# A change to a kernel

A Trainium2 kernel in Tile. Each change is traced through the code before it is run; then its result is given, and at the end why.

## The inputs

From the reference program:

~~~python
D_MODEL = 1024
BATCH = 1
SEQ = 1024
DEPTH = 1
GRID_W = 64
CTX_LEN = 256
EPS = 1e-6
RG_WIDTH = D_MODEL
RG_BLOCKS = 16
RG_BLOCK = RG_WIDTH // RG_BLOCKS
RG_C = 8.0
CONV_W = 4
CONV_PAD_LEFT = 2
ML_WIDTH = D_MODEL
ML_HEADS = 4
ML_HEAD_DIM = ML_WIDTH // ML_HEADS
ML_QKV_BLOCK = 4
ML_CHUNK = 64
N_IN = 2 * RG_WIDTH + 2 * ML_WIDTH + 2 * D_MODEL
D_FF = int(math.ceil(8 * D_MODEL / 3 / 256)) * 256
kernel_name = "hybrid_rglru_mlstm_dit_block"
~~~

The reference program's inputs, by name, type and shape:

~~~text
x: float32 [1, 1024, 1024]
c: float32 [1, 1024]
ctx: float32 [1, 256, 1024]
c_ctx: float32 [1024]
w_mod: float32 [1, 1024, 6144]
b_mod: float32 [1, 6144]
norm1_g: float32 [1, 1024]
norm2_g: float32 [1, 1024]
w_in: float32 [1, 1024, 6144]
rg_conv_w: float32 [1, 4, 1024]
rg_conv_b: float32 [1, 1024]
rg_wa: float32 [1, 2, 16, 64, 64]
rg_ba: float32 [1, 2, 1024]
rg_wx: float32 [1, 2, 16, 64, 64]
rg_bx: float32 [1, 2, 1024]
rg_lambda: float32 [1, 2, 1024]
ml_conv_w: float32 [1, 4, 1024]
ml_conv_b: float32 [1, 1024]
ml_wq: float32 [1, 256, 4, 4]
ml_wk: float32 [1, 256, 4, 4]
ml_wv: float32 [1, 256, 4, 4]
ml_wi: float32 [1, 2, 3072, 4]
ml_bi: float32 [1, 2, 4]
ml_wf: float32 [1, 2, 3072, 4]
ml_bf: float32 [1, 2, 4]
ml_norm_g: float32 [1, 1024]
ml_skip: float32 [1, 1024]
w_branch_rg: float32 [1, 1024, 1024]
w_branch_ml: float32 [1, 1024, 1024]
w_out: float32 [1, 1024, 1024]
w_ffn_in: float32 [1, 1024, 5632]
w_ffn_out: float32 [1, 2816, 1024]
final_norm_g: float32 [1024]
~~~

## The kernel

This version passes the check below. Parts that the changes do not touch are left out, as marked.

~~~python
from contextlib import ExitStack
import concourse.bass as bass
import concourse.tile as tile
from concourse import mybir
from concourse._compat import with_exitstack
F32 = mybir.dt.float32
F32R = mybir.dt.float32r
AF = mybir.ActivationFunctionType
ALU = mybir.AluOpType
PSUM = bass.MemoryType.PSUM
DRAM = bass.MemoryType.DRAM
D = 1024
T = 1024
TC = 256
KT = 8
EPS = 1e-6
NFF = 22
LP = 1284
XL = 1287
LAT = 259
NH = 4
NEG = -1e30
AHEAD = 3
EARLY = 8
KEEP = 4
MPP = 4
ENG4 = {mybir.EngineType.PE, mybir.EngineType.Activation, mybir.EngineType.DVE, mybir.EngineType.Pool}
VEC = {}
# ... lines 29 to 33 left out
NVEC = _o
@with_exitstack
def hybrid_block(ctx, tc, xT, ctxT, vec, gbias, wmod, wmt, win, wbr, wbm, wo, wfi, wfo, qkvt, wif, rgw,
                 ident_d, masks_d, sel_d, gsel_d, outT, dbg=None):
    nc = tc.nc
    def pool(name, bufs=1, space=None):
        kw = {} if space is None else {"space": space}
        if space is not DRAM:
            kw["reuse_waits"] = "tile"
        return tc.tile_pool(name=name, bufs=bufs, **kw)
    cp = ctx.enter_context(pool("const"))
    wp = ctx.enter_context(pool("wts"))
    ap = ctx.enter_context(pool("acts"))
    dp = ctx.enter_context(pool("dram", space=DRAM))
    vt = cp.tile([128, NVEC], F32, name="vt")
    nc.sync.dma_start(vt, vec)
    def V(name, i=0, n=1):
        o = VEC[name][0] + i
        return vt[:, o:o + n]
    ident = cp.tile([128, 128], F32, name="ident")
    sel = cp.tile([128, 2], F32, name="sel")
    ones = cp.tile([128, 128], F32, name="ones")
    nc.gpsimd.memset(ones, 1.0)
    modc = cp.tile([128, 48, 2], F32, name="modc")
    a1 = cp.tile([128, KT, 2], F32, name="a1")
    a2 = cp.tile([128, KT], F32, name="a2")
    g1q = cp.tile([128, KT], F32, name="g1q")
    g2h = cp.tile([128, KT], F32, name="g2h")
    s2 = cp.tile([128, KT, 32], F32, name="s2")
    sp = cp.tile([128, 16], F32, name="sp")
    nsp = cp.tile([128, 16], F32, name="nsp")
    skh = cp.tile([128, KT], F32, name="skh")
    s_xm = dp.tile([KT, 128, LP], F32, name="s_xm")
    s_G = dp.tile([128, KT, 128], F32, name="s_G")
    s_v = dp.tile([KT, 128, 10, 128], F32, name="s_v")
    s_y = dp.tile([2, KT, 128, T], F32, name="s_y")
    s_g = dp.tile([2, KT, 128, T], F32, name="s_g")
    s_xs = dp.tile([KT, 128, T], F32, name="s_xs")
    s_h = dp.tile([NFF, 128, T], F32, name="s_h")
    s_e = dp.tile([EARLY, 2, 128, 512], F32, name="s_e")
    s_s = dp.tile([1, T], F32, name="s_s")
    s_row = dp.tile([2, 2, 10, NH, 128], F32, name="s_row")
    def load_split(src, pl=None, tag="w", bufs=2, late=False):
        pl = wp if pl is None else pl
        r = wp.tile([128, KT, 128], F32, tag="wr", name="wr", bufs=3)
        nc.sync.dma_start(r, src)
        h = pl.tile([128, KT, 128], F32R, tag=tag + "h", name="wh", bufs=bufs)
        nc.gpsimd.tensor_scalar(h, r, 1.0, 0.0, op0=ALU.mult, op1=ALU.add)
        l = pl.tile([128, KT, 128], F32R, tag=tag + "l", name="wl", bufs=bufs)
        def low():
            nc.vector.tensor_tensor(l, r, h.bitcast(F32), op=ALU.subtract)
        if late:
            return h, l, low, r
        low()
        return h, l
    def gemm(w, movs, ks=range(KT), k0=0, k1=KT - 1):
        wh, wl = w[:2]
        for k in ks:
            f, e = k == k0, k == k1
            for o, h, l in movs:
                nc.tensor.matmul(o, lhsT=wh[:, k], rhs=h(k), start=f, stop=False)
            for o, h, l in movs:
                nc.tensor.matmul(o, lhsT=wh[:, k], rhs=l(k), start=False, stop=False)
            for o, h, l in movs:
                nc.tensor.matmul(o, lhsT=wl[:, k], rhs=h(k), start=False, stop=e)
    def at(h, k, sl):
        return h[k][:, sl] if isinstance(h, list) else h[:, k, sl]
    sls = [slice(0, 512), slice(512, 1024)]
    def halves(ps, h, l):
        return [(ps[:, t], (lambda k, t=t: at(h, k, sls[t])), (lambda k, t=t: at(l, k, sls[t]))) for t in range(2)]
    def act_pool():
        return (ap.tile([128, KT, T], F32R, tag="ah", name="ah"), ap.tile([128, KT, T], F32R, tag="al", name="al"))
    def rstd_cols(pool_, v, n, tag):
        P = v.shape[0]
        y = pool_.tile([P, n], F32, tag=tag + "y", name="ry")
        u = pool_.tile([P, n], F32, tag=tag + "u", name="ru")
        nc.scalar.activation(u, v, AF.Sqrt)
        nc.vector.reciprocal(y, u)
        nc.vector.tensor_tensor(u, y, y, op=ALU.mult)
        nc.vector.tensor_tensor(u, u, v, op=ALU.mult)
        nc.vector.tensor_scalar(u, u, -0.5, 1.5, op0=ALU.mult, op1=ALU.add)
        nc.vector.tensor_tensor(y, y, u, op=ALU.mult)
        return y
    def rms_cols(pool_, pc, acc, n):
        for c in range(n):
            nc.tensor.matmul(pc[:, c:c + 1], lhsT=acc[:, c * 128:(c + 1) * 128], rhs=ones[:, 0:1], start=True, stop=True)
        v = pool_.tile([128, n], F32, tag="rmsv", name="rmsv")
        nc.vector.tensor_scalar(v, pc[:, 0:n], 1.0 / D, EPS, op0=ALU.mult, op1=ALU.add)
        return rstd_cols(pool_, v, n, "rms")
    def bcast_col(pool_, y, out):
        dg = pool_.tile([128, 128], F32, tag="dg", name="dg", bufs=4)
        nc.vector.tensor_scalar(dg, ident, y, None, op0=ALU.mult)
        nc.tensor.matmul(out, lhsT=ones, rhs=dg, start=True, stop=True)
    def rms_bcast(pool_, pp, ctag, acc, n, outs):
        y = rms_cols(pool_, pp.tile([128, 512], F32, tag=ctag, name="prms"), acc, n)
        for c in range(n):
            bcast_col(pool_, y[:, c:c + 1], outs(c))
    def log1p_exp_neg(pool_, ab, tag):
        P, n = ab.shape
        d = pool_.tile([P, n], F32, tag=tag + "d", name="lpd")
        l = pool_.tile([P, n], F32, tag=tag + "l", name="lpl")
        z = pool_.tile([P, n], F32, tag=tag + "z", name="lpz")
# ... lines 136 to 146 left out
    def modulate(pool_, x_k, m, a, sh, rb, h, l, tag, n):
        tmp = pool_.tile([128, n], F32, tag=tag, name="mtmp", bufs=2)
        nc.vector.scalar_tensor_tensor(tmp, x_k, a, rb, op0=ALU.mult, op1=ALU.mult)
        nc.scalar.activation(h, tmp, AF.Identity, bias=sh)
        nc.vector.scalar_tensor_tensor(l, tmp, sh, h.bitcast(F32), op0=ALU.add, op1=ALU.subtract)
    def conv(y, X, cw, cb, m):
        nc.vector.tensor_scalar(y, X[:, 0:LP], V(cw, m), V(cb, m), op0=ALU.mult, op1=ALU.add)
        for j in range(1, 4):
            nc.vector.scalar_tensor_tensor(y, X[:, j:j + LP], V(cw, 8 * j + m), y, op0=ALU.mult, op1=ALU.add)
    def conv_pads(X):
        nc.gpsimd.memset(X[:, 0:2], 0.0)
        nc.gpsimd.memset(X[:, 258:261], 0.0)
        nc.gpsimd.memset(X[:, 1285:1287], 0.0)
    uh, ul = act_pool()
    midp = tc.tile_pool(name="mid", bufs=1)
    mid = midp.__enter__()
    cols = mid.tile([128, 3, 128], F32, name="cols")
    decs = mid.tile([128, 128], F32, name="decs")
    ucp = tc.tile_pool(name="uc", bufs=1)
    uc = ucp.__enter__()
    ch = uc.tile([128, KT, TC], F32R, name="ch")
    cl = uc.tile([128, KT, TC], F32R, name="cl")
    wfp = tc.tile_pool(name="wf", bufs=1, side="right", reuse_waits="tile")
    wf_ = wfp.__enter__()
    with ExitStack() as es:
        es0 = ExitStack()
        pg_ = es0.enter_context(pool("p0g", bufs=3, space=PSUM))
        ps_ = es0.enter_context(pool("p0s", bufs=2, space=PSUM))
        xpp = tc.tile_pool(name="xp", bufs=3, reuse_waits="tile")
        xp = xpp.__enter__()
        def new_x():
            X = xp.tile([128, XL], F32, tag="X", name="X")
            conv_pads(X)
            return X
        def put_latent(X, pg):
            Xv = X[:, 261:1285].rearrange("p (w r) -> p w r", r=16)
            for t in range(2):
                nc.scalar.activation(Xv[:, :, 8 * t:8 * t + 8], pg[:, t].rearrange("p (r w) -> p w r", r=8), AF.Copy)
        with pool("p0") as p0:
            nc.sync.dma_start(sel, sel_d)
            nc.sync.dma_start(ident, ident_d)
            t = p0.tile([128, 16], F32, name="sil")
# ... lines 189 to 194 left out
            ab = p0.tile([128, 16], F32, name="lamab")
            nc.scalar.activation(ab, lam, AF.Abs)
            log1p_exp_neg(p0, ab, "lam")
            nc.vector.tensor_scalar(sp, lam, -1.0, 0.0, op0=ALU.mult, op1=ALU.max)
            nc.vector.tensor_tensor(sp, sp, ab, op=ALU.add)
            nc.vector.tensor_scalar(sp, sp, 8.0, None, op0=ALU.mult)
            nc.vector.tensor_scalar(nsp, sp, -1.0, None, op0=ALU.mult)
            nc.vector.tensor_scalar(skh, V("skip", 0, 8), 0.5, None, op0=ALU.mult)
            x_sb, c_sb = {}, {}
            def load_mod(*idx):
                for i in idx:
                    wms[i] = p0.tile([128, KT, 128], F32, tag="wm", name="wm", bufs=4)
                    nc.sync.dma_start(wms[i], wmod[i])
            def load_x(k):
                x_sb[k] = p0.tile([128, T], F32, tag="x", name="x", bufs=5)
                nc.sync.dma_start(x_sb[k], xT[:, k])
            def load_c():
                for j in range(2):
                    t_ = p0.tile([128, KT, 128], F32, tag="wm", name="wm", bufs=4).rearrange("p (a b) c -> p a (b c)", b=2)
                    nc.sync.dma_start(t_, ctxT[:, 4 * j:4 * j + 4])
                    for k in range(4):
                        c_sb[4 * j + k] = t_[:, k]
            accl, sqx = [p0.tile([128, T], F32, name=n) for n in ("accl", "sqx")]
            accc = p0.tile([128, TC], F32, name="accc")
            rb = p0.tile([128, T], F32, name="rb")
            shw = p0.tile([128, 3], F32, name="shw")
            wms = {}
            load_mod(8, 9)
            load_x(0)
            wfirst = [load_split(win[16], wf_, "f", late=True)]
            load_mod(10, 11)
            load_x(1)
            wfirst.append(load_split(win[17], wf_, "f", late=True))
            load_x(2)
            psms = {}
            def mod_a(*idx):
                psb = ps_.tile([128, 512], F32, tag="s", name="psmod")
                for i, ix in enumerate(idx):
                    r = wms[ix]
                    for k in range(KT):
                        q = k % 4
                        nc.tensor.matmul(psb[32 * q:32 * q + 32, 128 * i:128 * i + 128], lhsT=s2[:, k], rhs=r[:, k],
                                         start=k < 4, stop=k >= 4, tile_position=(0, 32 * q))
                mo = p0.tile([128, 512], F32, tag="mo", name="mo", bufs=2)
                nc.scalar.activation(mo[:, 0:128 * len(idx)], psb[:, 0:128 * len(idx)], AF.Copy)
                psms[idx] = mo
            def mod_b(*idx):
                mo, n, i0 = psms[idx], len(idx), idx[0]
                psm = ps_.tile([128, 512], F32, tag="s", name="psm")
                for i in range(n):
                    nc.tensor.matmul(psm[:, 2 * i:2 * i + 2], lhsT=mo[:, 128 * i:128 * i + 128], rhs=sel, start=True, stop=True)
                nc.vector.tensor_tensor(modc[:, i0:i0 + n], psm[:, 0:2 * n].rearrange("p (k c) -> p k c", c=2),
                                        V("b_mod", i0, n).unsqueeze(2).to_broadcast([128, n, 2]), op=ALU.add)
                if i0 >= 8:
                    k = i0 - 8
                    nc.vector.scalar_tensor_tensor(a1[:, k:k + n], modc[:, i0:i0 + n], 1.0,
                                                   V("n1g", k, n).unsqueeze(2).to_broadcast([128, n, 2]), op0=ALU.add, op1=ALU.mult)
            def ctx_sums():
                for k in range(KT):
                    if k == 0:
                        nc.scalar.activation(accc, c_sb[0], AF.Square)
                    else:
                        sq = p0.tile([128, TC], F32, tag="sqc", name="sqc", bufs=2)
                        nc.scalar.activation(sq, c_sb[k], AF.Square)
                        nc.gpsimd.tensor_tensor(accc, accc, sq, op=ALU.add)
            KB = (4, 5, 6, 7, 3, 0, 1, 2)
            def part(k, *ms):
                for m in ms:
                    gemm(wfirst[m], halves(pgs[m], uh, ul), [k], *((0, 7), (0, 7), (3, 2), (KB[0], KB[-1]))[m])
            def un_h(k):
                nc.scalar.activation(uh[:, k], x_sb[k], AF.Copy, scale=a1[:, k, 0:1])
            def un_lo(k):
                nc.vector.scalar_tensor_tensor(ul[:, k], x_sb[k], a1[:, k, 0:1], uh[:, k].bitcast(F32), op0=ALU.mult, op1=ALU.subtract)
            def un_sq(k):
                sq = accl if k == 0 else (rb, sqx)[k % 2]
                nc.scalar.activation(sq, x_sb[k], AF.Square)
                if k:
                    nc.vector.tensor_tensor(accl, accl, sq, op=ALU.add)
            def normed(k):
                nc.vector.scalar_tensor_tensor(x_sb[k], x_sb[k], a1[:, k, 0:1], rb, op0=ALU.mult, op1=ALU.mult)
                nc.scalar.activation(uh[:, k], x_sb[k], AF.Identity, bias=modc[:, k, 0:1])
            def normed_low(k):
                h, l = uh[:, k].bitcast(F32), ul[:, k]
                nc.vector.scalar_tensor_tensor(l, x_sb[k], modc[:, k, 0:1], h, op0=ALU.add, op1=ALU.subtract)
            with tc.manual_schedule(engines=ENG4):
                pgs = [pg_.tile([128, 2, 512], F32, tag="g", name="pg") for _ in range(3)]
# ... lines 281 to 283 left out
                load_x(3)
                wfirst.append(load_split(win[18], late=True))
                load_x(4)
                un_h(0)
                wfirst[0][2]()
                un_lo(0)
                mod_a(10, 11)
                load_mod(14, 15)
                un_h(1)
                un_lo(1)
                wfirst[1][2]()
                un_sq(0)
                load_x(5)
                mod_b(10, 11)
                part(0, 0, 1)
                un_h(2)
                un_lo(2)
                un_sq(1)
                load_x(6)
                part(1, 0, 1)
                mod_a(12, 13)
                un_h(3)
                un_lo(3)
                wfirst[2][2]()
                un_sq(2)
                load_x(7)
                part(2, 0, 1)
                mod_b(12, 13)
                load_mod(4, 5, 6, 7)
                un_h(4)
                un_lo(4)
                part(3, 0, 1)
                mod_a(14, 15)
                un_sq(3)
# ... lines 318 to 320 left out
                un_sq(4)
                part(3, 2)
                part(4, 0, 1)
                un_h(6)
                un_lo(6)
                un_sq(5)
                load_mod(0, 1, 2, 3)
                part(4, 2)
                un_h(7)
                un_lo(7)
                un_sq(6)
                un_sq(7)
                part(5, 0, 1)
                yr = rms_cols(p0, ps_.tile([128, 512], F32, tag="s", name="prms"), accl, 8)
                part(5, 2)
                mod_a(4, 5, 6, 7)
                part(6, 0)
                rbl = []
                for j in range(2):
                    rbl.append(ps_.tile([128, 512], F32, tag="s", name="rbl"))
                    for c in range(4):
                        bcast_col(p0, yr[:, 4 * j + c:4 * j + c + 1], rbl[j][:, c * 128:c * 128 + 128])
                    nc.scalar.activation(rb[:, sls[j]], rbl[j], AF.Copy)
                part(6, 1, 2)
                mod_b(4, 5, 6, 7)
                part(7, 0, 1, 2)
                normed(4)
                normed(5)
                normed_low(4)
                load_x(0)
                mod_a(0, 1, 2, 3)
                load_c()
                part(0, 2)
                mod_b(0, 1, 2, 3)
                xs = [new_x() for _ in range(3)]
                normed(6)
                normed_low(5)
                load_x(1)
                put_latent(xs[0], pgs[0])
                part(1, 2)
                normed(7)
                normed_low(6)
                load_x(2)
                put_latent(xs[1], pgs[1])
                psh = ps_.tile([128, 512], F32, tag="s", name="psh")
                def psh_mm(m):
                    for kk in range(KT):
                        nc.tensor.matmul(psh[:, m:m + 1], lhsT=wfirst[m][3][:, kk], rhs=modc[:, kk, 0:1], start=kk == 0, stop=kk == KT - 1)
                psh_mm(0)
                part(2, 2)
                wfirst.append(load_split(win[19], late=True))
                normed(3)
                normed_low(7)
                put_latent(xs[2], pgs[2])
                wfirst[3][2]()
                es0.close()
                pg_ = es.enter_context(pool("p1g", bufs=2, space=PSUM))
                ps_ = es.enter_context(pool("p1s", bufs=3, space=PSUM))
                pc_ = es.enter_context(pool("p1p", bufs=1, space=PSUM))
                pgs.append(pg_.tile([128, 2, 512], F32, tag="g", name="pg"))
                ctx_sums()
                for i, k in enumerate(KB):
                    if 5 <= i + 2 < KT:
                        normed(KB[i + 2])
                    if 4 <= i + 1 < KT:
                        normed_low(KB[i + 1])
                    part(k, 3)
                    if i < 2:
                        psh_mm(i + 1)
                    if i == 2:
                        nc.vector.tensor_copy(shw, psh[:, 0:3])
                    if i == 3:
                        yc = rms_cols(p0, pc_.tile([128, 512], F32, tag="c", name="prms"), accc, 2)
                    if i == 5:
                        rbc = ps_.tile([128, 512], F32, tag="s", name="rbc")
                        for c in range(2):
                            bcast_col(p0, yc[:, c:c + 1], rbc[:, c * 128:c * 128 + 128])
                    if i in (0, 2, 4):
                        m = i // 2
                        X = xs[m]
                        xv = X[:, 261:1285].rearrange("p (w r) -> p w r", r=16)
                        nc.gpsimd.tensor_tensor(xv, xv, rb.rearrange("p (r w) -> p w r", r=16), op=ALU.mult)
                    if i in (3, 5, 7):
                        m = (i - 3) // 2
                        X = xs[m]
                        nc.scalar.activation(X[:, 261:1285], X[:, 261:1285], AF.Identity, bias=shw[:, m:m + 1])
                for k in range(KT):
                    nc.vector.scalar_tensor_tensor(c_sb[k], c_sb[k], a1[:, k, 1:2], rbc[:, 0:TC], op0=ALU.mult, op1=ALU.mult)
                    nc.scalar.activation(ch[:, k], c_sb[k], AF.Identity, bias=modc[:, k, 1:2])
                for k in range(KT):
                    nc.vector.scalar_tensor_tensor(cl[:, k], c_sb[k], modc[:, k, 1:2], ch[:, k].bitcast(F32), op0=ALU.add, op1=ALU.subtract)
            pgs = pgs[3:]
        with pool("p1") as p1:
            qvp = tc.tile_pool(name="qv", bufs=1, side="right", reuse_waits="tile")
            qv = qvp.__enter__()
            qk = qv.tile([128, 3, KT, 128], F32, name="qk")
            wi = qv.tile([128, 3, KT, 32], F32, name="wi")
            G = qv.tile([128, KT, 128], F32, name="G")
            wv = p1.tile([128, KT, 128], F32, name="wv")
            M = p1.tile([128, KT, 2, 32], F32, name="M")
            gacc = p1.tile([128, LP], F32, name="gacc")
            gs = p1.tile([128, 16], F32, name="gsel")
            gb = p1.tile([128, 2], F32, name="gb")
# ... lines 424 to 429 left out
            def small_mats():
                nc.vector.tensor_scalar(wi[:, 1], wi[:, 1], 1.0 / 16.0, None, op0=ALU.mult)
                for m in range(KT):
                    ps = ps_.tile([128, 512], F32, tag="s", name="psG")
                    nc.tensor.matmul(ps[:, 0:128], lhsT=qk[:, 0, m], rhs=qk[:, 1, m], start=True, stop=True)
                    nc.tensor.matmul(ps[:, 128:160], lhsT=qk[:, 0, m], rhs=wi[:, 0, m], start=True, stop=False)
                    nc.tensor.matmul(ps[:, 128:160], lhsT=qk[:, 1, m], rhs=wi[:, 1, m], start=False, stop=True)
                    nc.tensor.matmul(ps[:, 160:192], lhsT=qk[:, 2, m], rhs=wi[:, 2, m], start=True, stop=True)
                    nc.vector.tensor_copy(G[:, m], ps[:, 0:128])
                    nc.vector.tensor_scalar(M[:, m, 0], ps[:, 128:160], 0.5, None, op0=ALU.mult)
                    nc.vector.tensor_copy(M[:, m, 1], ps[:, 160:192])
            pcs = []
            def latent(m):
                wfirst.append(load_split(win[16 + m]))
                pgs.append(pg_.tile([128, 2, 512], F32, tag="g", name="pg"))
                gemm(wfirst[m], halves(pgs[-1], uh, ul))
            def context(m):
                pcs.append(pc_.tile([128, 512], F32, tag="c", name="pc"))
                gemm(wfirst[m], [(pcs[-1][:, 0:TC], lambda k: ch[:, k], lambda k: cl[:, k])])
            small_mats()
            nc.gpsimd.dma_start(s_G, G)
            qvp.__exit__(None, None, None)
            context(0)
            for m in range(KT):
                if m < 3:
                    X = xs[m]
                else:
                    X = new_x()
                    put_latent(X, pgs.pop(0))
                nc.scalar.activation(X[:, 2:258], pcs.pop(0)[:, 0:TC], AF.Copy)
                if m == 1:
                    wfp.__exit__(None, None, None)
# ... lines 462 to 465 left out
                y = p1.tile([128, LP], F32, tag="cy", name="cy", bufs=1)
                conv(y, X, "mlcw", "mlcb", m)
                xm = p1.tile([128, LP], F32, tag="xm", name="xm", bufs=3)
# ... lines 469 to 471 left out
                vs = p1.tile([128, 10, 128], F32, tag="vs", name="vs", bufs=2)
                for c0 in (0, 4, 8):
                    n = min(4, 10 - c0)
                    pv = ps_.tile([128, 512], F32, tag="s", name="pv")
                    for c in range(c0, c0 + n):
                        o = 2 + c * 128 if c < 2 else 261 + (c - 2) * 128
                        nc.tensor.matmul(pv[:, (c - c0) * 128:(c - c0 + 1) * 128], lhsT=X[:, o:o + 128], rhs=wv[:, m],
                                         start=True, stop=True)
                    nc.scalar.activation(vs[:, c0:c0 + n], pv[:, 0:n * 128], AF.Copy)
                nc.gpsimd.dma_start(s_v[m], vs)
                if m % 2 == 0:
                    prev = (X, xm)
                else:
                    for a, b in ((0, 512), (512, 1024), (1024, LP)):
                        ps = ps_.tile([128, 512], F32, tag="s", name="pgt")
                        srcs = ((m - 1, 0, prev[1], 0), (m - 1, 1, prev[0], 2), (m, 0, xm, 0), (m, 1, X, 2))
                        for q, (mm, j, s, o) in enumerate(srcs):
                            nc.tensor.matmul(ps[32 * q:32 * q + 32, 0:b - a], lhsT=M[:, mm, j], rhs=s[:, a + o:b + o],
                                             start=True, stop=True, tile_position=(0, 32 * q))
                        if m == 1:
                            nc.vector.tensor_copy(gacc[:, a:b], ps[:, 0:b - a])
                        else:
                            nc.vector.tensor_tensor(gacc[:, a:b], gacc[:, a:b], ps[:, 0:b - a], op=ALU.add)
            def tok(c):
                return c * 128 + (0 if c < 2 else LAT - 256)
            rwp = tc.tile_pool(name="rows", bufs=1, side="right", reuse_waits="tile")
            rw_ = rwp.__enter__()
            def rt(nm, n=128):
                return rw_.tile([128, n], F32, name=nm)
            pgr = ps_.tile([128, 512], F32, tag="s", name="pgr")
            for c in range(10):
                nc.tensor.matmul(pgr[:, 16 * c:16 * c + 16], lhsT=gacc[:, tok(c):tok(c) + 128], rhs=gs, start=True, stop=True)
            gcol = rw_.tile([128, 2, 2, 64], F32, name="gcol")
            nc.gpsimd.memset(gcol, 0.0)
# ... lines 506 to 508 left out
            pr = ps_.tile([128, 512], F32, tag="s", name="prow")
            LI, LF, ab = rt("LI"), rt("LF"), rt("ab")
            for j, dst in ((0, LI), (1, LF)):
                nc.tensor.transpose(pr[:, 128 * j:128 * j + 128], gcol[:, j].rearrange("p d x -> p (d x)"), ident)
                nc.scalar.activation(dst, pr[:, 128 * j:128 * j + 128], AF.Identity, bias=gb[:, j:j + 1])
            nc.vector.scalar_tensor_tensor(ab, LF, -1.0, LF, op0=ALU.mult, op1=ALU.max)
            log1p_exp_neg(rw_, ab, "lf")
# ... lines 516 to 525 left out
            pe = ps_.tile([128, 512], F32, tag="s", name="pend")
            er = rw_.tile([1, 4, 128], F32, name="er")
# ... lines 528 to 531 left out
            for h in range(NH):
                for o, st, i0 in ((slice(h, 40, 4), None, 0.0), (slice(68 + h, 63, -4), None, 0.0),
                                  (slice(100 + h, 71, -4), 64 + h, None)):
                    init = i0 if st is None else er[:, 2, st:st + 1]
                    nc.vector.tensor_tensor_scan(er[:, 2, o], er[:, 0, o], er[:, 1, o], init, op0=ALU.add, op1=ALU.max)
            for o, i0, n in ((4, 0, 36), (64, 68, 4), (100, 64, 4), (72, 76, 28)):
# ... lines 538 to 544 left out
            for p_, o in ((lo, 127), (hi, 0)):
                nc.vector.tensor_copy(ae[p_], A[p_, o:o + 1])
            nc.scalar.activation(si, A, AF.Exp, bias=mp)
            nc.scalar.activation(ws, LI, AF.Exp, bias=ae)
            nc.scalar.activation(mm, mm, AF.Exp, scale=-1.0)
            nc.scalar.activation(ae, ae, AF.Exp, bias=mp)
            for d in range(2):
                for j, t in enumerate((A, si)):
                    nc.sync.dma_start(s_row[j, d].rearrange("c h t -> (c h) t"), t[64 * d:64 * d + 40])
            dg = rt("dgd")
            nc.vector.tensor_scalar(dg, ident, ae, None, op0=ALU.mult)
            pk = ps_.tile([128, 512], F32, tag="s", name="pcol")
            for j, t in enumerate((LI, ws, mm)):
                nc.tensor.transpose(pk[:, 128 * j:128 * j + 128], t, ident)
            nc.tensor.matmul(pk[:, 384:512], lhsT=ones, rhs=dg, start=True, stop=True)
            nc.vector.tensor_copy(cols, pk[:, 0:384].rearrange("p (a b) -> p a b", a=3))
            nc.vector.tensor_copy(decs, pk[:, 384:512])
# ... lines 562 to 565 left out
    def side_gemm(mi):
        w = load_split(win[mi])
        pg = pg_.tile([128, 2, 512], F32, tag="g", name="pg")
        gemm(w, halves(pg, uh, ul))
        return pg
    def side_tanh(pg, t):
        nc.scalar.activation(t, pg.rearrange("p a b -> p (a b)"), AF.Tanh, scale=0.5)
        return t
    def side_store(j, m, pg, t):
        nc.gpsimd.dma_start(s_g[j, m], side_tanh(pg, t))
    sides = [(j, m) for j in range(2) for m in range(KT)]
    with pool("p2") as p2, pool("p2c", bufs=1, space=PSUM) as pc_:
        def rg_in(m):
            w = load_split(win[m])
            pg = pg_.tile([128, 2, 512], F32, tag="g", name="pg")
            pc = pc_.tile([128, 512], F32, tag="c", name="pc")
            gemm(w, halves(pg, uh, ul) + [(pc[:, 0:TC], lambda k: ch[:, k], lambda k: cl[:, k])])
            X = p2.tile([128, XL], F32, tag="X", name="X", bufs=3)
            conv_pads(X)
            nc.scalar.activation(X[:, 2:258], pc[:, 0:TC], AF.Copy)
            nc.scalar.activation(X[:, 261:1285], pg.rearrange("p a b -> p (a b)"), AF.Copy)
            xc = p2.tile([128, LP], F32, tag="xc", name="xc", bufs=2)
            conv(xc, X, "rgcw", "rgcb", m)
            return xc
        def rg_xsplit(xc):
            xh = p2.tile([128, LP], F32R, tag="xh", name="xh", bufs=2)
            xl = p2.tile([128, LP], F32R, tag="X", name="xl", bufs=3)
            nc.scalar.activation(xh, xc, AF.Identity)
            nc.vector.tensor_tensor(xl, xc, xh.bitcast(F32), op=ALU.subtract)
            return xh, xl
        def rg_weights(m):
            rw = wp.tile([128, KT, 128], F32, tag="wr", name="rw", bufs=3)[:, 0:4]
            nc.sync.dma_start(rw, rgw[:, m])
            rh = p2.tile([128, 4, 128], F32R, tag="rh", name="rh", bufs=1)
            rl = p2.tile([128, 4, 128], F32R, tag="rl", name="rl", bufs=1)
            nc.gpsimd.tensor_scalar(rh, rw, 1.0, 0.0, op0=ALU.mult, op1=ALU.add)
            nc.vector.tensor_tensor(rl, rw, rh.bitcast(F32), op=ALU.subtract)
            return rh, rl
        def rg_gates(m, xc, xh, xl, rh, rl):
            rr, ii = [], []
            for d in range(2):
                for j, (bn, dst) in enumerate((("ba", rr), ("bx", ii))):
                    pt = pc_.tile([128, 1536], F32, tag="gt", name="pt")
                    for a, b in ((0, 512), (512, 1024), (1024, LP)):
                        q = 2 * d + j
                        nc.tensor.matmul(pt[:, a:b], lhsT=rh[:, q], rhs=xh[:, a:b], start=True, stop=False)
                        nc.tensor.matmul(pt[:, a:b], lhsT=rh[:, q], rhs=xl[:, a:b], start=False, stop=False)
                        nc.tensor.matmul(pt[:, a:b], lhsT=rl[:, q], rhs=xh[:, a:b], start=False, stop=True)
                    g = p2.tile([128, LP], F32, tag=f"g{j}", name="g", bufs=2)
                    nc.scalar.activation(g, pt[:, 0:LP], AF.Sigmoid, bias=V(bn, 8 * d + m))
                    dst.append(g)
                nc.gpsimd.tensor_tensor(ii[d], ii[d], xc, op=ALU.mult)
            return rr, ii
        def rg_gelu_gemm(m):
            w = load_split(win[8 + m])
            pg = pg_.tile([128, 2, 512], F32, tag="g", name="pg")
            gemm(w, halves(pg, uh, ul))
            return pg
        def rg_gelu_in(m, pg):
            pgf = pg.rearrange("p a b -> p (a b)")
            gs = p2.tile([128, T], F32, tag="gs", name="gs", bufs=1)
            gx = p2.tile([128, T], F32, tag="gx", name="gx", bufs=1)
            nc.scalar.activation(gx, pgf, AF.Copy)
            nc.scalar.activation(gs, gx, AF.Square)
            nc.gpsimd.tensor_scalar(gs, gs, 0.044715, 1.0, op0=ALU.mult, op1=ALU.add)
            nc.gpsimd.tensor_tensor(gs, gs, gx, op=ALU.mult)
            return gs, gx
        def rg_out(m, rr, ii, gs, gx):
            av = []
            for d in range(2):
                a = p2.tile([128, LP], F32, tag="a", name="a", bufs=2)
                nc.scalar.activation(a, rr[d], AF.Exp, scale=nsp[:, 8 * d + m:8 * d + m + 1])
                nc.scalar.activation(rr[d], rr[d], AF.Tanh, scale=sp[:, 8 * d + m:8 * d + m + 1])
                a2_ = p2.tile([128, LP], F32, tag="a2", name="a2_", bufs=1)
# ... lines 640 to 645 left out
            for d in range(2):
# ... lines 647 to 649 left out
                if d == 0:
                    c_, l_, i_ = slice(0, 256), slice(LAT, LAT + T), slice(255, 256)
                else:
                    c_, l_, i_ = slice(255, None, -1), slice(e, LAT - 1, -1), slice(0, 1)
                nc.vector.tensor_tensor_scan(b[:, c_], a[:, c_], b[:, c_], 0.0, op0=ALU.mult, op1=ALU.add)
# ... lines 655 to 659 left out
        with tc.manual_schedule(engines={mybir.EngineType.Activation}):
            xc = rg_in(0)
            xs_ = rg_xsplit(xc)
            for m in range(KT):
                rw_ = rg_weights(m)
                nxc = rg_in(m + 1) if m < KT - 1 else None
                last = m == KT - 1
                gp = rg_gelu_gemm(m) if last else None
                if last:
                    sj, sm = sides.pop(0)
                    sg = side_gemm(32 + 8 * sj + sm)
                gates = rg_gates(m, xc, *xs_, *rw_)
                if last:
                    side_store(sj, sm, sg, p2.tile([128, LP], F32, tag="xc", name="st", bufs=2)[:, 0:T])
# ... lines 674 to 679 left out
    sidep = tc.tile_pool(name="side", bufs=1, side="right", reuse_waits="tile")
    sp_ = sidep.__enter__()
    def gate_out(n):
        for _ in range(n):
            j, m = sides.pop(0)
            side_store(j, m, side_gemm(32 + 8 * j + m), sp_.tile([128, T], F32, tag="t4", name="t4", bufs=3))
    with pool("p3") as p3, pool("p3s", bufs=4, space=PSUM) as ps_:
        masks = p3.tile([128, 2, 128], F32, name="masks")
        G = p3.tile([128, KT, 128], F32, name="G")
        nc.sync.dma_start(masks, masks_d)
        nc.sync.dma_start(G, s_G)
        def head(h, tm):
            xa = []
            for k in range(2):
                xk = p3.tile([128, LP], F32, tag="xa", name="xa", bufs=2)
                nc.sync.dma_start(xk, s_xm[2 * h + k])
                xa.append(xk)
            vv = p3.tile([128, 10, 257], F32, tag="vv", name="vv", bufs=1)
# ... lines 698 to 700 left out
            SW = p3.tile([128, 2, 8, 128], F32, tag="SW", name="SW", bufs=1)
            Sb = p3.tile([128, 2, 8, 128], F32, tag="Sb", name="Sb", bufs=1)
# ... lines 703 to 705 left out
            def col(j, c, d):
                o = 64 * d + 4 * c + h
                return cols[:, j, o:o + 1]
            q = p3.tile([128, 2, T], F32, tag="q", name="q", bufs=1)
            for k in range(2):
                pq = pg_.tile([128, 2, 512], F32, tag="g", name="pq")
# ... lines 712 to 715 left out
            for c0 in (0, 4):
                pS = ps_.tile([128, 4, 128], F32, tag="s", name="pS")
# ... lines 718 to 727 left out
            hb = p3.tile([128, 8, 256], F32, tag="hb", name="hb", bufs=1)
            mv = p3.tile([128, 8, 2], F32, tag="mv", name="mv", bufs=2)
            C = [None, None]
            kt = p3.tile([128, 10, 256], F32, tag="kt", name="kt", bufs=1)
            def keys(c):
                pT = ps_.tile([128, 512], F32, tag="s", name="pT")
                for k in range(2):
                    nc.tensor.transpose(pT[:, 128 * k:128 * k + 128], xa[k][:, tok(c):tok(c) + 128], ident)
                nc.scalar.activation(kt[:, c], pT[:, 0:256], AF.Copy)
            def wkeys(d, c):
                xw = p3.tile([128, 256], F32, tag="xw", name="xw", bufs=4)
                nc.gpsimd.tensor_scalar(xw, kt[:, c], col(1, c, d), None, op0=ALU.mult)
                return xw
            def wq(d, c):
                qs = p3.tile([128, 2, 128], F32, tag="qs", name="qs", bufs=4)
                nc.gpsimd.tensor_tensor(qs, q[:, :, (c - 2) * 128:(c - 1) * 128],
                                        Sb[:, d:d + 1, c - 2].to_broadcast([128, 2, 128]), op=ALU.mult)
                return qs
            def prep(d, c, last):
                return (wq(d, c) if c >= 2 else None), (None if last else wkeys(d, c))
            def step(d, c, pre):
                qs, xw = pre
                if c >= 2:
                    l = c - 2
                    po = ps_.tile([128, 512], F32, tag="s", name="po")
# ... lines 753 to 755 left out
                if xw is not None:
                    Cn = p3.tile([128, 2, 257], F32, tag=f"C{d}", name="Cn", bufs=2)
                    for k in range(2):
                        pC = ps_.tile([128, 512], F32, tag="s", name="pC")
# ... lines 760 to 767 left out
                if c >= 2:
                    r = p3.tile([128, 1], F32, tag="r", name="r", bufs=4)
                    den = p3.tile([128, 1], F32, tag="den", name="den", bufs=4)
# ... lines 771 to 776 left out
                    else:
                        nc.vector.scalar_tensor_tensor(hb[:, l], po[:, 0:256], r, hb[:, l], op0=ALU.mult, op1=ALU.add)
                        st = p3.tile([128, 6], F32, tag="st", name="st", bufs=2)
# ... lines 780 to 785 left out
            def ahead(i):
                if i < len(todo):
                    d, c, last = todo[i]
                    if not last and c not in done:
                        done.add(c)
                        keys(c)
                    pre[i] = prep(d, c, last)
# ... lines 793 to 797 left out
            v = p3.tile([128, 8], F32, tag="lnv", name="lnv")
# ... lines 799 to 802 left out
            for k in range(2):
                m = 2 * h + k
                y = p3.tile([128, T], F32, tag="y", name="y", bufs=1)
                for c0 in (0, 4):
                    pT = ps_.tile([128, 512], F32, tag="s", name="pT2")
# ... lines 808 to 818 left out
        for h in range(NH):
            tm = [side_tanh(side_gemm(24 + 2 * h + k), sp_.tile([128, T], F32, tag="t4", name="t4", bufs=3)) for k in range(2)]
# ... lines 821 to 825 left out
    if True:
        def mix_tiles():
            return ([mp_.tile([128, T], F32R, tag=f"yh{k}", name="yh") for k in range(KT)],
                    [mp_.tile([128, T], F32R, tag=f"yl{k}", name="yl") for k in range(KT)])
        def reload(h, l, src):
            nc.sync.dma_start(l.bitcast(F32), src)
            nc.scalar.activation(h, l.bitcast(F32), AF.Identity)
            nc.vector.tensor_tensor(l, l.bitcast(F32), h.bitcast(F32), op=ALU.subtract)
# ... lines 834 to 843 left out
        finp = tc.tile_pool(name="fin", bufs=1, side="right", reuse_waits="tile")
# ... lines 845 to 847 left out
        xs = fin.tile([128, KT, T], F32, name="xs")
# ... lines 849 to 851 left out
        srow = mp_.tile([128, T], F32, name="srow")
        nc.sync.dma_start(srow, s_s.to_broadcast([128, T]))
        def mod_late(n):
            i0 = mods[0]
            for _ in range(n):
                i = mods.pop(0)
                r = wp.tile([128, KT, 128], F32, tag="wr", name="wr", bufs=3).rearrange("p a b -> p (a b)")
                nc.sync.dma_start(r, wmt[i - 16])
                nc.vector.tensor_tensor_reduce(r, r, srow, 1.0, 0.0, op0=ALU.mult, op1=ALU.add, accum_out=modc[:, i, 0:1])
            nc.vector.tensor_tensor(modc[:, i0:i0 + n, 0], modc[:, i0:i0 + n, 0], V("b_mod", i0, n), op=ALU.add)
        mh, ml = None, None
        nw = load_split(wbr[0])
        for pass_ in range(2 * KT):
# ... lines 865 to 867 left out
            pg = pg_.tile([128, 2, 512], F32, tag="g", name="pg")
# ... lines 869 to 875 left out
            else:
# ... lines 877 to 879 left out
                tg = mp_.tile([128, T], F32, tag="tg", name="tg", bufs=1)
# ... lines 881 to 895 left out
        def area(t, o):
            return lambda k: t[:, 2 * o + k // 2, sls[k % 2]]
# ... lines 898 to 900 left out
        def out_proj(m, t, acc):
            sl = sls[t]
            w = load_split(wo[m])
            po = pg_.tile([128, 2, 512], F32, tag="g", name="po")
# ... lines 905 to 909 left out
            else:
                sq = fin.tile([128, 512], F32, tag="sq", name="sq", bufs=1)
                nc.scalar.activation(sq, xs[:, m, sl], AF.Square)
                nc.vector.tensor_tensor(acc, acc, sq, op=ALU.add)
        def scaled(m, t, rb):
            z = xs[:, m, sls[t]]
            nc.vector.scalar_tensor_tensor(z, z, a2[:, m:m + 1], rb, op0=ALU.mult, op1=ALU.mult)
            return z
        def shifted(z, m, h, l):
            sh = modc[:, 24 + m, 0:1]
            nc.scalar.activation(h, z, AF.Identity, bias=sh)
            nc.vector.scalar_tensor_tensor(l, z, sh, h.bitcast(F32), op0=ALU.add, op1=ALU.subtract)
        accs = [fin.tile([128, 512], F32, tag="acc", name="acc", bufs=2) for _ in range(2)]
        for m in range(KT):
            out_proj(m, 0, accs[0])
        for m in range(KT + 2):
            if m < KT:
                out_proj(m, 1, accs[1])
            if m == 0:
                y = rms_cols(fin, pg_.tile([128, 2, 512], F32, tag="g", name="prms")[:, 0], accs[0], 4)
            elif m == 1:
                pr = pg_.tile([128, 2, 512], F32, tag="g", name="pr")[:, 0]
# ... lines 932 to 938 left out
        dsh = fin.tile([128, 4], F32, name="dsh")
# ... lines 940 to 944 left out
    for n in ("T2", "T3", "T4"):
        hl_ = [ts.tile([128, 4, 512], F32R, tag=n + x, name="t" + x) for x in "hl"]
        opB[n] = tuple((lambda k, t_=t_: t_[:, k]) for t_ in hl_)
    pq = ctx.enter_context(pool("ffg", bufs=8, space=PSUM))
    def bank(tag="p", bufs=8):
        return pq.tile([128, 512], F32, tag=tag, name="p" + tag, bufs=bufs)
    def prod(w, B):
        (wh, wl), (bh, bl) = w, B
        o = bank()
        n = 4
        for k in range(n):
            nc.tensor.matmul(o, lhsT=wh(k), rhs=bh(k), start=k == 0, stop=False)
            nc.tensor.matmul(o, lhsT=wh(k), rhs=bl(k), start=False, stop=False)
            nc.tensor.matmul(o, lhsT=wl(k), rhs=bh(k), start=False, stop=k == n - 1)
        return o
    def half(w, j):
        return tuple((lambda k, x=x: x[:, 4 * j + k]) for x in w)
    def tile_c():
        return cr.tile([128, 512], F32, tag="c", name="c", bufs=12)
    def add(o, v, p):
        nc.vector.tensor_tensor(o, v, p, op=ALU.add)
        return o
    class Quad:
        def __init__(self, src0, src1):
            self.src = src0, src1
            self.r0 = self.raw(src0)
            self.early = False
            h = wp.tile([128, KT, 128], F32R, tag="wh", name="wh", bufs=2)
            nc.gpsimd.tensor_scalar(h, self.r0, 1.0, 0.0, op0=ALU.mult, op1=ALU.add)
            l = wp.tile([128, KT, 128], F32R, tag="wl", name="wl", bufs=2)
            nc.vector.tensor_tensor(l, self.r0, h.bitcast(F32), op=ALU.subtract)
            self.w0 = h, l
        def raw(self, src):
            r = wp.tile([128, KT, 128], F32, tag="wr", name="wr", bufs=3)
            nc.sync.dma_start(r, src)
            return r
        def combos(self):
# ... lines 982 to 984 left out
            def parts(v):
                h = ff.tile([128, 4, 128], F32R, tag="oh", name="oh", bufs=6)
                l = ff.tile([128, 4, 128], F32R, tag="ol", name="ol", bufs=6)
                nc.gpsimd.tensor_scalar(h, v, 1.0, 0.0, op0=ALU.mult, op1=ALU.add)
                nc.vector.tensor_tensor(l, v, h.bitcast(F32), op=ALU.subtract)
                return tuple((lambda k, x=x: x[:, k]) for x in (h, l))
            def comb(a, b, op):
                v = ff.tile([128, 4, 128], F32, tag="os", name="os", bufs=3)
                nc.vector.tensor_tensor(v, a, b, op=op)
                return v
# ... lines 995 to 1001 left out
        def first(self, kept=None):
            ps = [prod(half(self.w0, i), opB[n]) for i, n in ((0, "B11"), (1, "B21"))]
            self.uv = [tile_c() for _ in range(2)]
            for i in range(2):
                nc.scalar.activation(self.uv[i], ps[i], AF.Copy)
                if kept is not None:
                    nc.sync.dma_start(kept[i], self.uv[i])
            self.kept = kept
# ... lines 1010 to 1024 left out
    NP = NFF // 2
    crp = pool("cs")
    cr = crp.__enter__()
    def quad(n):
        j, kind = n // 2, n % 2
        return Quad(wfi[j + kind * NFF], wfi[j + NP + kind * NFF])
# ... lines 1031 to 1058 left out
    def gated(j, kind, q, gs):
        if kind == 0:
            for p in q:
                t = ff.tile([128, 512], F32, tag="th", name="th", bufs=2)
                nc.scalar.activation(t, p, AF.Tanh, scale=0.5)
                nc.vector.scalar_tensor_tensor(p, t, 1.0, p, op0=ALU.add, op1=ALU.mult)
            return q
        for i, p in enumerate(q):
            nc.vector.tensor_tensor(p, gs[i], p, op=ALU.mult)
            f, t = ((j, 0), (j + NP, 1), (j + NP, 0), (j, 1))[i]
            nc.gpsimd.dma_start(s_h[f, :, sls[t]], p)
# ... lines 1070 to 1072 left out
    def hidden(f, pl, tag, bufs):
        i = order.index(f) % KT
        if i // 4 not in hhl:
            hhl[i // 4] = ap.tile([128, KT, T], F32R, tag=("ah", "al")[i // 4], name="hh")
        hh, hl = (hhl[i // 4][:, i % 4 + o] for o in (0, 4))
        g = pl.tile([128, KT, 128], F32, tag=tag, name="g", bufs=bufs).rearrange("p a b -> p (a b)")
        nc.sync.dma_start(g, s_h[f])
        nc.scalar.activation(hh, g, AF.Identity)
        nc.vector.tensor_tensor(hl, g, hh.bitcast(F32), op=ALU.subtract)
        return hh, hl
# ... lines 1083 to 1095 left out
    fin = ctx.enter_context(tc.tile_pool(name="res", bufs=1, side="right", reuse_waits="tile"))
    xs = fin.tile([128, KT, T], F32, name="xs")
    with pool("ffo") as fp:
        warm = fp.tile([128, 1], F32, name="warm")
# ... lines 1100 to 1102 left out
        def out_part(po, m, sl, ws, hs):
            n = len(hs)
            for i in range(n):
                (wh, wl), (hh, hl) = ws[i], hs[i]
                nc.tensor.matmul(po, lhsT=wh[:, m], rhs=hh[:, sl], start=i == 0, stop=False)
                nc.tensor.matmul(po, lhsT=wh[:, m], rhs=hl[:, sl], start=False, stop=False)
                nc.tensor.matmul(po, lhsT=wl[:, m], rhs=hh[:, sl], start=False, stop=i == n - 1)
        def group(fs):
            return [hidden(f, fp, "fg", 3) for f in fs], [load_split(wfo[f], fp, "o", 6) for f in fs]
# ... lines 1112 to 1122 left out
        def last_out(sl, hooks, last=False):
            n = sl.stop - sl.start
            acc = fp.tile([128, 512], F32, tag="acc", name="acc", bufs=3)
            for m in range(KT):
# ... lines 1127 to 1132 left out
                else:
                    sq = fp.tile([128, 512], F32, tag="sq", name="sq", bufs=2)[:, 0:n]
# ... lines 1135 to 1141 left out
        class Norm:
            def __init__(self, sl, acc, last=False):
                self.sl, self.acc, self.last, self.n = sl, acc, last, sl.stop - sl.start
            def cols(self):
                self.y = rms_cols(fp, bank(), self.acc, self.n // 128)
            def out(self):
# ... lines 1148 to 1151 left out
                if not self.last:
                    rs = fp.tile([128, 512], F32, tag="rs", name="rs", bufs=2)
# ... lines 1154 to 1168 left out
    def __init__(self, t):
        self.t = t
    def tile(self, *a, **k):
        return self.t
_INS = ["xT", "ctxT", "vec", "gbias", "wmod", "wmt", "win", "wbr", "wbm", "wo", "wfi", "wfo", "qkvt", "wif", "rgw",
        "ident", "masks", "sel", "gsel"]
def layout(inputs):
    import numpy as np
    f = {k: np.asarray(v) for k, v in inputs.items()}
    def chan(v):
        v = v.reshape(-1, 128)
        return v.T
    def tiles(w):
        K, N = w.shape
        return np.ascontiguousarray(w.reshape(K // 128, 128, N // 128, 128).transpose(2, 1, 0, 3))
    def toks(x):
        return np.ascontiguousarray(x[0].T.reshape(KT, 128, -1).transpose(1, 0, 2))
# ... lines 1186 to 1232 left out
        "win": tiles(f["w_in"][0]), "wbr": tiles(f["w_branch_rg"][0]), "wbm": tiles(f["w_branch_ml"][0]),
# ... lines 1234 to 1238 left out
def kernel(**inputs):
# ... lines 1240 to 1247 left out
    for name in _INS:
        a = _np.ascontiguousarray(lay[name])
        arrays[f"in_{name}"] = a
        args.append(nc.dram_tensor(f"in_{name}", a.shape, _mybir.dt.from_np(a.dtype), kind="ExternalInput").ap())
    args.append(nc.dram_tensor("out_0", (128, KT, T), F32, kind="ExternalOutput").ap())
# ... lines 1253 to 1258 left out
~~~

## The check

Each version is built for the chip and then run in the instruction-level simulator with its race detector on. The run must end, and the outputs must be finite and agree with the reference within bounds. A version can fail by a data race, a semaphore race, a deadlock, NaN or inf, wrong values, a read of memory that it has not written, or a refusal by the build. The simulator fills memory that was never written with NaN and refuses most reads of bytes that still belong to an earlier tile. Tile gives a tile its slot at its first write; tiles of one tag take their slots in the order in which the code first writes them, while other ready work may be reordered; a deadlock over slots is found when the kernel is built.

## Change 1, to the kernel above

~~~diff
--- before.py
+++ after.py
@@ -73,9 +73,9 @@
     s_e = dp.tile([EARLY, 2, 128, 512], F32, name="s_e")
     s_s = dp.tile([1, T], F32, name="s_s")
     s_row = dp.tile([2, 2, 10, NH, 128], F32, name="s_row")
-    def load_split(src, pl=None, tag="w", bufs=2, late=False):
+    def load_split(src, pl=None, tag="w", bufs=2, late=False, rp=None):
         pl = wp if pl is None else pl
-        r = wp.tile([128, KT, 128], F32, tag="wr", name="wr", bufs=3)
+        r = (rp or wp).tile([128, KT, 128], F32, tag="wr", name="wr", bufs=1 if rp else 3)
         nc.sync.dma_start(r, src)
         h = pl.tile([128, KT, 128], F32R, tag=tag + "h", name="wh", bufs=bufs)
         nc.gpsimd.tensor_scalar(h, r, 1.0, 0.0, op0=ALU.mult, op1=ALU.add)
@@ -221,7 +221,7 @@
             wms = {}
             load_mod(8, 9)
             load_x(0)
-            wfirst = [load_split(win[16], wf_, "f", late=True)]
+            wfirst = [load_split(win[16], wf_, "f", late=True, rp=p0)]
             load_mod(10, 11)
             load_x(1)
             wfirst.append(load_split(win[17], wf_, "f", late=True))
@@ -362,53 +362,51 @@
                 normed_low(6)
                 load_x(2)
                 put_latent(xs[1], pgs[1])
-                psh = ps_.tile([128, 512], F32, tag="s", name="psh")
-                def psh_mm(m):
-                    for kk in range(KT):
-                        nc.tensor.matmul(psh[:, m:m + 1], lhsT=wfirst[m][3][:, kk], rhs=modc[:, kk, 0:1], start=kk == 0, stop=kk == KT - 1)
-                psh_mm(0)
                 part(2, 2)
                 wfirst.append(load_split(win[19], late=True))
                 normed(3)
                 normed_low(7)
                 put_latent(xs[2], pgs[2])
                 wfirst[3][2]()
+                normed(0)
+                normed_low(3)
+                ctx_sums()
+                normed(1)
+                normed_low(0)
                 es0.close()
                 pg_ = es.enter_context(pool("p1g", bufs=2, space=PSUM))
                 ps_ = es.enter_context(pool("p1s", bufs=3, space=PSUM))
                 pc_ = es.enter_context(pool("p1p", bufs=1, space=PSUM))
                 pgs.append(pg_.tile([128, 2, 512], F32, tag="g", name="pg"))
-                ctx_sums()
+                psh = ps_.tile([128, 512], F32, tag="s", name="psh")
+                pshl = [(m, kk) for m in range(3) for kk in range(KT)]
                 for i, k in enumerate(KB):
-                    if 5 <= i + 2 < KT:
-                        normed(KB[i + 2])
-                    if 4 <= i + 1 < KT:
-                        normed_low(KB[i + 1])
-                    part(k, 3)
-                    if i < 2:
-                        psh_mm(i + 1)
+                    for w, u in ((0, uh), (0, ul), (1, uh)):
+                        for t in range(2):
+                            nc.tensor.matmul(pgs[3][:, t], lhsT=wfirst[3][w][:, k], rhs=u[:, k, sls[t]], start=i == 0 and w == 0 and u is uh,
+                                             stop=i == 7 and w == 1)
+                        if pshl:
+                            m, kk = pshl.pop(0)
+                            nc.tensor.matmul(psh[:, m:m + 1], lhsT=wfirst[m][3][:, kk], rhs=modc[:, kk, 0:1], start=kk == 0, stop=kk == KT - 1)
+                    if i == 1:
+                        yc = rms_cols(p0, pc_.tile([128, 512], F32, tag="c", name="prms"), accc, 2)
+                        normed(2)
+                        normed_low(1)
+                        rbc = ps_.tile([128, 512], F32, tag="s", name="rbc")
                     if i == 2:
-                        nc.vector.tensor_copy(shw, psh[:, 0:3])
-                    if i == 3:
-                        yc = rms_cols(p0, pc_.tile([128, 512], F32, tag="c", name="prms"), accc, 2)
-                    if i == 5:
-                        rbc = ps_.tile([128, 512], F32, tag="s", name="rbc")
                         for c in range(2):
                             bcast_col(p0, yc[:, c:c + 1], rbc[:, c * 128:c * 128 + 128])
-                    if i in (0, 2, 4):
-                        m = i // 2
-                        X = xs[m]
-                        xv = X[:, 261:1285].rearrange("p (w r) -> p w r", r=16)
-                        nc.gpsimd.tensor_tensor(xv, xv, rb.rearrange("p (r w) -> p w r", r=16), op=ALU.mult)
-                    if i in (3, 5, 7):
-                        m = (i - 3) // 2
-                        X = xs[m]
-                        nc.scalar.activation(X[:, 261:1285], X[:, 261:1285], AF.Identity, bias=shw[:, m:m + 1])
-                for k in range(KT):
-                    nc.vector.scalar_tensor_tensor(c_sb[k], c_sb[k], a1[:, k, 1:2], rbc[:, 0:TC], op0=ALU.mult, op1=ALU.mult)
-                    nc.scalar.activation(ch[:, k], c_sb[k], AF.Identity, bias=modc[:, k, 1:2])
+                        normed_low(2)
+                        for kk in range(KT):
+                            nc.vector.scalar_tensor_tensor(c_sb[kk], c_sb[kk], a1[:, kk, 1:2], rbc[:, 0:TC], op0=ALU.mult, op1=ALU.mult)
+                            nc.scalar.activation(ch[:, kk], c_sb[kk], AF.Identity, bias=modc[:, kk, 1:2])
+                nc.vector.tensor_copy(shw, psh[:, 0:3])
                 for k in range(KT):
                     nc.vector.scalar_tensor_tensor(cl[:, k], c_sb[k], modc[:, k, 1:2], ch[:, k].bitcast(F32), op0=ALU.add, op1=ALU.subtract)
+                for m, X in enumerate(xs):
+                    xv = X[:, 261:1285].rearrange("p (w r) -> p w r", r=16)
+                    nc.gpsimd.tensor_tensor(xv, xv, rb.rearrange("p (r w) -> p w r", r=16), op=ALU.mult)
+                    nc.scalar.activation(X[:, 261:1285], X[:, 261:1285], AF.Identity, bias=shw[:, m:m + 1])
             pgs = pgs[3:]
         with pool("p1") as p1:
             qvp = tc.tile_pool(name="qv", bufs=1, side="right", reuse_waits="tile")
~~~

### Trace

1. The hunks in order.
 - `load_split` gains `rp`. The raw tile `r` comes from `rp` with `bufs=1`, otherwise from `wp` tag `wr` with 3 buffers.
 - `wfirst[0]` passes `rp=p0`, which adds one 4096-byte slot to `p0`.
 - `psh` and `psh_mm` leave the old `p0s` pool. `normed(0)`, `normed_low(3)`, `ctx_sums()`, `normed(1)`, `normed_low(0)` move ahead of `es0.close()`.
 - `psh` is now a `p1s` tile, tag `s`. `pshl` lists 24 (m, kk) pairs.
 - `part(k, 3)` is unrolled, with one `psh` matmul after each pair of `pgs[3]` matmuls.
 - `rms_cols` of the context moves to i==1, and `bcast_col` with the context scaling to i==2. The `shw` copy and the scaling of `xs` move behind the loop.

2. Raw weights. `psh` reads `wfirst[m][3]` for m = 0, 1, 2 until late. Does the load of `win[19]` now take a slot still holding one of them? In `wp`, `wr` has 3 slots. Among the printed calls `win[17]`, `win[18]` and `win[19]` fill them, since `win[16]` sits in `p0`. So all four raw tiles live together. The next `wr` allocation is made past the loop, and waits for the last reader of a slot. The `p0` tile is last read by psh m=0, inside `with pool("p0")`. No conflict.

3. Space, in bytes per partition, since it is near the limit.
 - Constants without `vt`: 512+8+512+384+64+32+32+32+1024+64+64+32 = 2760.
 - `wp`: 12288+8192+8192 = 28672.
 - `ap`: 65536. `mid`: 1536+512 = 2048. `uc`: 16384.
 - `wf` on the right: two `fh` and two `fl`, 16384.
 - `xp`: 3 × 5148 = 15444.
 - `p0`: x 20480, wm 16384, accl+sqx+rb 12288, accc 1024, sqc 2048, mo 4096, dg 2048, new wr 4096, together 62464.
 - The sum is 209692. The Trainium skill's SBUF page gives about 208 KiB usable, which leaves about 3,100 for `vt` and the small tiles. The known small `p0` tiles (sil, lamab, three log1p tiles, shw, rms) are some 400. `vt` has the named vectors: b_mod 48, conv weights 64, conv biases 16, lam 16, gate biases 32, and several of 8 or 16, so of the order of 1 KB. `NVEC` and part of the `p0` setup are left out. The visible sum fits, with around 2 KB to spare; the total cannot be closed exactly.

4. Who writes `uh`/`ul` before each new read? KB is 4,5,6,7,3,0,1,2.
 - i=0..3 reads k=4..7: `normed` and `normed_low` of those ran earlier; `normed_low(7)` stands before the block.
 - i=4, k=3: `normed(3)`, then `normed_low(3)` before the loop.
 - i=5, k=0: both before the loop.
 - i=6, k=1: `normed(1)` before the loop, `normed_low(1)` at i==1.
 - i=7, k=2: `normed(2)` at i==1, `normed_low(2)` at i==2.
 Every write precedes its read in the code, so the tracked dependence points the right way.

5. Overwrites. Does an earlier `normed` destroy un-normalised data still in use? `normed(0)` overwrites `uh[:, 0]`, last read raw by `part(0, 2)`; `normed(1)` follows `part(1, 2)`; `normed(2)` and `normed(3)` follow `part(2, 2)` and `part(3, 2)`. All those matmuls are earlier in PE order, and the write waits on them.

6. Slots of tag `x`, five of them. The reloads of x0, x1, x2 stand after `normed_low(4)`, `normed_low(5)`, `normed_low(6)`. Could `normed(0)` wait on the slot of x3, whose last reader `normed_low(3)` is behind it on DVE? The old loop also had `normed(0)` before `normed_low(3)` at i=3 under manual order. Slots come from a free pool: x4 is released first, by `normed_low(4)`, and x0 takes that slot. x1 and x2 likewise take x5's and x6's. There is no cycle.

7. PSUM. Old pools: 3×2+2 = 8 banks; new: 2×2+3+1 = 8. `pgs[3]` and `psh` fall on banks of the old pools, so their first writes wait for `put_latent` reads on ACT. Those precede the added ACT work and depend only on earlier PE work. Tag `s` is first written by `psh` (i=0), then `rbc` (i=2): two of three slots.

8. Accumulation groups. Three (w, u) pairs times eight trips make 24 pops, exactly `pshl`. At i=0 psh gets m=0, kk=0,1,2; at i=2 its pairs 6,7,8 are (0,6),(0,7),(1,0); at i=7 (2,5),(2,6),(2,7). Per the PSUM page of the Trainium skill, a `first_mm` clears bits of its whole bank but not data. When (1,0) starts, column 0 is already finished, so its value stays. The interleaved `pgs[3]` groups are in other banks. Their start falls at i==0, w==0, `u is uh`, once per t, hence once per bank; stop falls at i==7, w==1. The three products equal those of `gemm`.

9. Engine cycles.
 - PE at i==1 waits for `accc`, from Pool adds fed by ACT squares of `c_sb`, loaded by DMA after `mod_a(0, 1, 2, 3)`; all earlier.
 - Then DVE scales `pc`, ACT takes the Sqrt, DVE finishes `yc`, then come `normed(2)` and `normed_low(1)`.
 - At i==2 DVE makes two `dg`, PE broadcasts, DVE runs `normed_low(2)` and then waits on `rbc`.
 - ACT at that point needs only DVE results. The relation is acyclic.
 - `c_sb[kk]` is rewritten after all squares read it; `cl` follows `ch`.

10. Operands. Could reordering break `shw`? `tensor_copy(shw, psh[:, 0:3])` stands after the last pop, and all three ACT biases follow it. Each X gets the Pool multiply by `rb`, both operands in SBUF, then the bias: the same arithmetic as before. GpSimd touches no PSUM. The context scaling takes one PSUM tensor, `rbc`, which VectorE allows. The inner names `m`, `kk`, `t`, `w` are reassigned before each use.

11. Release of `p0`. Pool now reads `rb` at the end; `p1` tiles over those bytes come later in the code and wait for that reader.

12. Weighing. The interleaved accumulation and early normalisation both close on bank separation and program order. The riskiest new access is the late read of `wfirst[0][3]`, closed by `rp=p0`, which keeps it out of the slot `win[19]` needs. What remains is SBUF space, where the printed sum fits with a small margin. The forecast is a pass, with a build refusal for space the main alternative.

Verdict before the run: it passes the check (chance of passing: 83 in 100).

### Result

The version passed the check.

## Why change 1 passed

A near version deadlocked:

~~~text
DeadlockException: Deadlock detected!
Tile X_1184 (needed by I-1185, InstMemset from kernel.py::157) is waiting for a slot of tag 'X' (without tag= or offset=, a tile's tag is its name) of pool 'xp' (bufs=3); all of that tag's slots are held by X_621, X_625, X_629.
Tile wr_659 (needed by I-660, InstDMACopy from kernel.py::79) is waiting for a slot of tag 'wr' (without tag= or offset=, a tile's tag is its name) of pool 'wts' (bufs=3); all of that tag's slots are held by wr_157, wr_168, wr_210.
If the tiles on a line above must be live at the same time, raise bufs= for their tag or give some of them another tag.
  line 1251, in kernel: with _tile.TileContext(nc) as tc:
~~~

From that version to this one:

~~~diff
--- before.py
+++ after.py
@@ -74,7 +74,7 @@
     s_s = dp.tile([1, T], F32, name="s_s")
     s_row = dp.tile([2, 2, 10, NH, 128], F32, name="s_row")
-    def load_split(src, pl=None, tag="w", bufs=2, late=False):
+    def load_split(src, pl=None, tag="w", bufs=2, late=False, rp=None):
         pl = wp if pl is None else pl
-        r = wp.tile([128, KT, 128], F32, tag="wr", name="wr", bufs=3)
+        r = (rp or wp).tile([128, KT, 128], F32, tag="wr", name="wr", bufs=1 if rp else 3)
         nc.sync.dma_start(r, src)
         h = pl.tile([128, KT, 128], F32R, tag=tag + "h", name="wh", bufs=bufs)
@@ -222,5 +222,5 @@
             load_mod(8, 9)
             load_x(0)
-            wfirst = [load_split(win[16], wf_, "f", late=True)]
+            wfirst = [load_split(win[16], wf_, "f", late=True, rp=p0)]
             load_mod(10, 11)
             load_x(1)
~~~

The easiest place to break is the raw weight tile that `psh` reads late. `psh` takes `lhsT=wfirst[m][3][:, kk]` for m = 0, 1, 2 inside the KB loop, and each trip's `psh` matmuls stand among matmuls that read `wfirst[3]`, the split of `win[19]`. Tag `wr` of `wts` has three slots. If `win[16]`, `win[17]` and `win[18]` hold all three, the load of `win[19]` waits for the last `psh` read of one of them. The m=0 reads end only at i=2, and those on PE follow `pgs[3]` matmuls that need `win[19]`. PE order is fixed by `tc.manual_schedule(engines=ENG4)`, so the wait closes a cycle.

The near version's message shows this: `wr_659` waits while `wr_157`, `wr_168` and `wr_210` hold the tag, likely the raw tiles of `win[16]`, `win[17]` and `win[18]`. The `X_1184` line is likely the follow-on: the three `xs` tiles cannot be finished and released while PE is stuck.

`rp=p0`, with `r = (rp or wp).tile(...)`, moves `win[16]` into `p0`. Then `win[17]`, `win[18]`, `win[19]` fill the three slots and nothing waits. The rule comes from the code's tag counts and the message.

On a chip. No chip run of this version is shown, and a pass in the simulator leaves that open.

The trace in hindsight. The forecast was right. Step 2 decided it: it counts `wr`, sees that `rp=p0` leaves three tiles for three slots, and the last step names that line as the protection. The near run confirms it.

Step 3 rests on left-out lines and an estimate of `vt`; the pass settles that SBUF space suffices. It also settles the doubts over DVE and PE order in steps 6 and 9.

To carry over. When a tile's last reader is moved behind, or between, instructions that need a later tile of the same tag, count the tiles live together against `bufs`, following the fixed engine order.
